# A change to a kernel

A Trainium2 kernel in raw Bass. Each change is traced through the code before it is run; then its result is given, and at the end why.

## The inputs

From the reference program:

~~~python
D_MODEL = 1024
BATCH = 1
SEQ = 1024
DEPTH = 1
DEC_BATCH = 8
DEC_SEQ = 8
PAST_LEN = 4096
PAGE_SIZE = 128
GLA_HEADS = 4
GLA_DV = D_MODEL // (2 * GLA_HEADS)
GLA_DK = GLA_DV // 2
GLA_GATE_RANK = 16
GLA_GATE_NORMALIZER = 16.0
GLA_CHUNK = 64
DIFF_HEADS = 4
DIFF_DV = D_MODEL // (2 * DIFF_HEADS)
DIFF_DH = DIFF_DV // 2
ROPE_THETA = 10000.0
Q_BLOCK = 128
_FF_RAW = -(-8 * D_MODEL // 3)
D_FF = -(-_FF_RAW // 256) * 256
PLE_DIM = 256
EPS = 1e-6
GLA_WIDTH = GLA_HEADS * GLA_DV
DIFF_WIDTH = DIFF_HEADS * DIFF_DV
MIX_WIDTH = GLA_WIDTH + DIFF_WIDTH
IN_SIZES = (GLA_HEADS * GLA_DK, GLA_HEADS * GLA_DK, GLA_WIDTH, GLA_WIDTH, GLA_GATE_RANK,
            DIFF_HEADS * 2 * DIFF_DH, DIFF_HEADS * 2 * DIFF_DH, DIFF_WIDTH)
IN_WIDTH = sum(IN_SIZES)
kernel_name = 'hybrid_gla_diffattn_step'
F32 = jnp.float32
_drawn_inputs = setup_inputs
def setup_inputs(seed: int = 0) -> dict:
    key = jax.random.key(seed)
    ks = iter(jax.random.split(key, 40))
    n_pages = PAST_LEN // PAGE_SIZE
    n_pool = (DEC_BATCH * n_pages * 5) // 4
    def nrm(shape, scale):
        return jax.random.normal(next(ks), shape, F32) * scale
    def gain(shape):
        return 1.0 + 0.05 * jax.random.normal(next(ks), shape, F32)
    perm = jax.random.permutation(next(ks), n_pool)
    page_table = perm[:DEC_BATCH * n_pages].reshape(DEC_BATCH, n_pages).astype(jnp.int32)
    return {
        'x_prompt': nrm((BATCH, SEQ, D_MODEL), 1.0),
        'x_sample': nrm((DEC_BATCH, DEC_SEQ, D_MODEL), 1.0),
        'p_prompt': nrm((DEPTH, BATCH, SEQ, PLE_DIM), 1.0),
        'p_sample': nrm((DEPTH, DEC_BATCH, DEC_SEQ, PLE_DIM), 1.0),
        'cache_k': nrm((DEPTH, n_pool, PAGE_SIZE, DIFF_HEADS, 2, DIFF_DH), 1.0),
        'cache_v': nrm((DEPTH, n_pool, PAGE_SIZE, DIFF_HEADS, DIFF_DV), 1.0),
        'state_gla': nrm((DEPTH, DEC_BATCH, GLA_HEADS, GLA_DK, GLA_DV), 1.0),
        'page_table': page_table,
        'attn_norm_g': gain((DEPTH, D_MODEL)),
        'w_in': nrm((DEPTH, D_MODEL, IN_WIDTH), D_MODEL ** -0.5),
        'w_gk2': nrm((DEPTH, GLA_GATE_RANK, GLA_HEADS * GLA_DK), GLA_GATE_RANK ** -0.5),
        'b_gk': nrm((DEPTH, GLA_HEADS * GLA_DK), 0.1),
        'q_norm_g': gain((DEPTH, DIFF_DH)),
        'k_norm_g': gain((DEPTH, DIFF_DH)),
        'lam_params': nrm((DEPTH, 4, DIFF_DH), 0.1),
        'gla_norm_g': gain((DEPTH, GLA_DV)),
        'diff_norm_g': gain((DEPTH, DIFF_DV)),
        'w_out': nrm((DEPTH, MIX_WIDTH, D_MODEL), MIX_WIDTH ** -0.5),
        'ffn_norm_g': gain((DEPTH, D_MODEL)),
        'w_ffn_gate': nrm((DEPTH, D_MODEL, D_FF), D_MODEL ** -0.5),
        'w_ffn_up': nrm((DEPTH, D_MODEL, D_FF), D_MODEL ** -0.5),
        'w_ffn_down': nrm((DEPTH, D_FF, D_MODEL), D_FF ** -0.5),
        'ple_norm_g': gain((DEPTH, D_MODEL)),
        'w_ple_gate': nrm((DEPTH, D_MODEL, D_MODEL), D_MODEL ** -0.5),
        'w_ple_proj': nrm((DEPTH, PLE_DIM, D_MODEL), PLE_DIM ** -0.5),
    }
def setup_inputs(seed=0):
    import zlib
    import numpy as np
    out = dict(_drawn_inputs(seed))
    spreads = {}
    factors = {'gla_norm_g': 3.152, 'ple_norm_g': 24.559, 'q_norm_g': 3.163, 'diff_norm_g': 3.203}
    for name, (base, spread) in spreads.items():
        noise = np.random.default_rng([zlib.crc32(name.encode()), seed]).standard_normal(out[name].shape)
        drawn = base * np.exp(spread * noise) if base else spread * noise
        out[name] = __import__('jax').numpy.asarray(drawn.astype(out[name].dtype))
    for name, factor in factors.items():
        out[name] = (out[name] * factor).astype(out[name].dtype)
    return out
~~~

## The kernel

This version passes the check below. Parts that the changes do not touch are left out, as marked.

~~~python
import math
from contextlib import ExitStack
import numpy as np
import concourse.bass as bass
from concourse import mybir
F32 = mybir.dt.float32
F32R = mybir.dt.float32r
I32 = mybir.dt.int32
ALU = mybir.AluOpType
ACT = mybir.ActivationFunctionType
AX = mybir.AxisListType
P = 128
# ... lines 13 to 15 left out
NS = DB * DS
SPAN = 364
T = 3 * SPAN
KT = D // P
# ... lines 20 to 22 left out
FF = 2816
# ... lines 24 to 29 left out
TT = NP // P + 1
# ... lines 31 to 75 left out
    m.raw, _ = m.at("w_raw", O_RAW, [P, 2, KT, P])
    m.whi, _ = m.at("w_hi", O_HL, [P, 3, KT, P], F32R)
    m.wlo, _ = m.at("w_lo", O_HL + 3 * 4096, [P, 3, KT, P], F32R)
# ... lines 79 to 101 left out
def f32(ap):
    return ap.bitcast(F32)
def spans(ap):
    return ap.rearrange("p (c n) -> p c n", n=SPAN)
def product(pe, out, whi, wlo, xhi, xlo, ks, between=()):
# ... lines 107 to 115 left out
def input_projection(nc, io, m, ps, scr, sems):
# ... lines 117 to 124 left out
    x_hi = sems("p1_x_hi")
    w_in = [sems(f"p1_w_in{u}") for u in range(2)]
    w_scaled = sems("p1_w_scaled")
    w_hi = sems("p1_w_hi")
    w_lo = sems("p1_w_lo")
    product_done = sems("p1_product_done")
    evacuated = sems("p1_evacuated")
    filled = sems("p1_filled")
    taken = sems("p1_taken")
# ... lines 134 to 149 left out
    dense, misc = ps["dense"], ps["misc"]
# ... lines 151 to 158 left out
    XT = len(fills)
# ... lines 160 to 200 left out
    with nc.Block() as block:
        @block.sync
        def _(sp):
# ... lines 204 to 210 left out
            def v_dst(t):
                new, smp = (io["new_v_prompt"], io["new_v_sample"]) if t < 4 else (scr["gv_p"], scr["gv_s"])
# ... lines 213 to 411 left out
        def _(pe):
# ... lines 413 to 452 left out
            def v_turn(t, u):
                first, second, third = turn(m.f[:, u], t * 3 + XT, (XT + 3 * u) % 2)
# ... lines 455 to 498 left out
        def _(dve):
# ... lines 500 to 509 left out
            def lo(s, slot):
                dve.wait_ge(w_hi, s + 1)
                dve.tensor_tensor(m.wlo[:, slot], m.raw[:, slot], f32(m.whi[:, slot]), ALU.subtract
                                  ).then_inc(w_lo, 1)
# ... lines 514 to 698 left out
def gla(nc, io, m, ps, scr, sems):
# ... lines 700 to 710 left out
    dense, misc = ps["dense"], ps["misc"]
# ... lines 712 to 1056 left out
NG = NPG // 4
NKV = DB * NG
LAG = NG + 1
# ... lines 1060 to 1069 left out
class Ring:
    SLOTS = 3
    def __init__(self):
# ... lines 1073 to 1079 left out
        for t in range(STEPS):
# ... lines 1081 to 1083 left out
            b, last = divmod(t - LAG - NG, NG)
# ... lines 1085 to 1091 left out
            b, last = divmod(t - NG, NG)
            if last == 0 and 0 <= b < DB:
                use(("new_s", b), "dve")
    def slot(self, key):
        return self.index[key] % self.SLOTS
    def filled(self, key):
# ... lines 1098 to 1112 left out
def attention(nc, io, m, ps, scr, sems):
# ... lines 1114 to 1134 left out
    bank = lambda n: ps["all"][:, n, :]
# ... lines 1136 to 1154 left out
    with nc.Block() as block:
# ... lines 1156 to 1289 left out
        def _(pe):
# ... lines 1291 to 1371 left out
            def turn_p(v):
                pe.wait_ge(d["exp_done"], v + 1)
                emptied(("p", v))
                for p in range(4):
                    ins = pe.transpose(ring_bank(("p", v))[:, p * P:p * P + P], m.pg[:, v % 2, p * P:p * P + P], ident)
                ins.then_inc(d["ring_filled"], 1)
# ... lines 1378 to 1432 left out
        def _(dve):
# ... lines 1434 to 1521 left out
            def take_p(v):
                dve.wait_ge(d["ring_filled"], ring.filled(("p", v)))
# ... lines 1524 to 1534 left out
            def finalize(b):
                dve.wait_ge(d["final"], b * 4 + 3)
                dve.wait_ge(d["pv_done"], NG * b + NG)
                if b:
                    dve.wait_ge(d["ring_filled"], ring.filled(("merge", b - 1)))
# ... lines 1540 to 1571 left out
KH = 4
A11, A12, A21, S3, S2, S1, A22, S4 = range(8)
UNIT_AT = (2, 5, 6, 7, 0, 1, 3, 4)
UNIT_FREE = (2, 4, 5, 7, 8, 9, 10, 11)
B11, B13, X1, B23, B21, X2, X3, X4, B22 = range(9)
PRODUCTS = ((A11, B11, 0, True), (A11, B13, 1, True), (A12, B23, 1, False), (A12, B21, 0, False),
            (A21, B13, 5, True), (A22, B23, 5, False), (S3, X3, 3, True), (S2, X2, 2, True),
            (S1, X1, 4, True), (A22, X4, 6, True), (S4, B22, 7, True))
NPROD, NUNIT, NEV = 11, 8, 9
GATE_TILES = FF // P
DOWN_GROUPS = ((0, 4), (8, 4), (16, 3))
# ... lines 1583 to 1592 stand in the diff
    names = ("w_scaled w_hi w_lo s_added product_done p1_copied evacuated h_added g_scaled u_scaled silu_done z_done z_stored "
             "x_raw x_hi x_lo ss_full rb_ln rb_done new_h_hi new_h_lo new_h_sq new_h_sum")
    s = {n: sems("p6_" + n) for n in names.split()}
    s["w_in"] = [sems(f"p6_w_in{u}") for u in range(2)]
    s["x_in"] = [sems(f"p6_x_in{n}") for n in range(7)]
    s["h_sq"], s["h_sum"] = sems("p5_h_sq"), sems("p5_h_sum")
    return s
def raw_of(m, t, unit):
    k = half_tiles(t)
    u, a = {A11: (0, 0), A12: (0, k), A21: (1, 0), A22: (1, k)}[unit]
    return m.raw[:, u, a:a + k, :]
def unit_source(m, t, unit):
    if unit in (S1, S2, S3, S4):
        return m.sraw[:, (S1, S2, S3, S4).index(unit), 0:half_tiles(t), :]
    return raw_of(m, t, unit)
def wait_raw(eng, s, t, u):
    if t < GATE_TILES:
        eng.wait_ge(s["w_scaled"], 2 * t + u + 1)
    else:
        eng.wait_ge(s["w_in"][u], 16 * (t + 1))
def unit_hi(act, m, s, t, unit):
    if t:
        act.wait_ge(s["product_done"], NPROD * (t - 1) + UNIT_FREE[unit])
    if unit in (S1, S2, S3, S4):
        act.wait_ge(s["s_added"], 4 * t + 1 + (S1, S3, S2, S4).index(unit))
    else:
        wait_raw(act, s, t, 0 if unit in (A11, A12) else 1)
    act.activation(m.uhi[unit][:, 0:half_tiles(t), :], unit_source(m, t, unit), ACT.Copy).then_inc(s["w_hi"], 1)
def unit_lo(dve, m, s, t, unit):
    dve.wait_ge(s["w_hi"], NUNIT * t + unit + 1)
    n = half_tiles(t)
    dve.tensor_tensor(m.ulo[unit][:, 0:n, :], unit_source(m, t, unit), f32(m.uhi[unit][:, 0:n, :]), ALU.subtract
                      ).then_inc(s["w_lo"], 1)
def unit_sums(dve, m, s, t):
    for u in range(2):
        wait_raw(dve, s, t, u)
    if t:
        dve.wait_ge(s["w_lo"], NUNIT * t)
# ... lines 1631 to 1637 left out
def hcols(m, k0, c, n=KH):
    return m.h[:, k0:k0 + n, c * SPAN:c * SPAN + SPAN]
def dense_memory(m):
# ... lines 1641 to 1644 left out
    both, o = m.at("rstd_and_products", O_RB, [P, 2, T])
# ... lines 1646 to 1656 left out
    m.xhi7, m.xlo7, m.xhif, m.xlof = ([parts[name, 0][:, n] for n in range(3)] + [parts[name, 1][:, n] for n in range(6)]
                                      for name in ("hi", "lo", "hi_raw", "lo_raw"))
    m.x_first = parts["hi", 0], parts["lo", 0]
    unit = KH * P * 4
# ... lines 1661 to 1671 left out
    m.hhi, o = m.at("h_hi", second, [P, KT, T], F32R)
    m.hlo, _ = m.at("h_lo", O_XL, [P, KT, T], F32R)
    m.phi, o = m.at("p_hi", O_XH, [P, 2, T], F32R)
    m.plo, o = m.at("p_lo", o, [P, 2, T], F32R)
    m.pwhi, o = m.at("w_proj_hi", o, [P, 2, KT, P], F32R)
    m.pwlo, o = m.at("w_proj_lo", o, [P, 2, KT, P], F32R)
    assert o <= O_XL, o
    o = second + KT * TB + 32
    three, o = m.at("ple_gate_and_y", o, [P, 3, T])
    m.gt, m.gp = three[:, 0], three[:, 1:3]
    m.p_in, _ = m.at("p_in", o, [P, TT, PLE])
    m.ys, o = m.at("y_stage", o, [P, 2, TT, P])
# ... lines 1684 to 1689 stand in the diff
    dve.wait_ge(s["new_h_sq"], n + 1)
    if n == 0:
        dve.tensor_copy(m.acc[:, :], last_squares(m)[0]).then_inc(s["new_h_sum"], 1)
    else:
        dve.wait_ge(s["new_h_sum"], n)
        dve.tensor_tensor(m.acc[:, :], m.acc[:, :], last_squares(m)[n], ALU.add).then_inc(s["new_h_sum"], 1)
# ... lines 1696 to 1704 stand in the diff
        act.wait_ge(s["h_sum"], n + 1 - len(squares))
    act.activation(squares[n % len(squares)], m.h[:, n], ACT.Square).then_inc(s["h_sq"], 1)
def h_sum(eng, m, s, n, squares):
    eng.wait_ge(s["h_sq"], n + 1)
    if n == 0:
        eng.tensor_copy(m.acc[:, :], squares[0]).then_inc(s["h_sum"], 1)
    else:
        eng.wait_ge(s["h_sum"], n)
        eng.tensor_tensor(m.acc[:, :], m.acc[:, :], squares[n % len(squares)], ALU.add).then_inc(s["h_sum"], 1)
def rstd_pe(pe, m, ps, s):
    for q in range(3):
        if q == 2:
            pe.wait_ge(s["rb_ln"], 1)
        pe.matmul(ps["misc"][q % 2][:, 0:SPAN], const(m, "ones"), m.acc[:, q * SPAN:q * SPAN + SPAN],
# ... lines 1719 to 1726 left out
def mixer(nc, io, m, ps, scr, sems):
# ... lines 1728 to 1730 left out
    w_in = [sems(f"p5_w_in{u}") for u in range(2)]
# ... lines 1732 to 1736 left out
    dense, misc = ps["dense"], ps["misc"]
# ... lines 1738 to 1741 left out
    last = m.a_o[0:NS, TT - 1, :]
    last_ss = m.a_ss[0:NS, TT - 1, :]
    def sync(sp):
        sp.wait_ge(os_stored, 16 * H)
        sp.dma_start(last, scr["os"]).then_inc(os_in, 16)
# ... lines 1747 to 1750 left out
        with sp.Fori(0, 3) as i:
            for u in range(2):
                sp.wait_ge(s["w_lo"], 2 * i + (u + 1))
                sp.dma_start(m.raw[:, u], w_dram[:, :, bass.ds(2 * i * P + (2 + u) * P, P)]).then_inc(w_in[u], 16)
        for u, name in enumerate(("w_ffn_gate", "w_ffn_up")):
            sp.wait_ge(s["w_lo"], 7 + u)
            sp.dma_start(m.raw[:, u], io[name].rearrange("o (k p) n -> p (o k) n", p=P)[:, :, 0:P]
                         ).then_inc(ffn_w_in[u], 16)
    def gpsimd(gp):
        def scale(u, gains, done):
            gp.tensor_tensor(m.raw[:, u], m.raw[:, u], gains.unsqueeze(2).broadcast_to([P, KT, P]), ALU.mult
                             ).then_inc(done, 1)
        with gp.Fori(1, 4) as i:
            for u in range(2):
                gp.wait_ge(w_in[u], i * 16 + 16)
# ... lines 1766 to 1769 left out
    def scalar(act):
        def hi(n, u):
            act.wait_ge(s["w_scaled"], n + 1)
            if not (isinstance(n, int) and n < 2):
                act.wait_ge(s["product_done"], n - 1)
            act.activation(m.whi[:, u], m.raw[:, u], ACT.Copy).then_inc(s["w_hi"], 1)
        def o_hi(j):
            w = tokens_of(j)
            act.wait_ge(s["o_turned"], j + 1)
            act.activation(m.xhi[:, 4:8, j * P:j * P + w], misc[j % 2].rearrange("p (h t) -> p h t", t=P)[:, :, 0:w],
                           ACT.Copy).then_inc(s["o_hi"], 1)
        def take_x(first, end):
            for n in range(first, end, 2):
                k, (c0, cn) = x_steps[n][0], CHUNKS[x_steps[n][1]]
                act.wait_ge(s["x_turned"], n + 1)
                act.activation(m.h[:, k, c0:c0 + cn], misc[0][:, 0:cn], ACT.Copy).then_inc(x_taken[0], 1)
        hi(0, 0)
        for h in range(H):
            act.activation(m.xhi[:, h], m.g[:, 4 + h], ACT.Copy).then_inc(s["g_hi"], 1)
# ... lines 1789 to 1799 left out
        hi(2, 0)
        take_x(16, 24)
        hi(3, 1)
        act.wait_ge(s["x_turned"], 24)
# ... lines 1804 to 1809 stand in the diff
                act.activation(m.x_first[0][:, 0:2, n, :], spans(m.h[:, n])[:, 0:3:2, :], ACT.Copy).then_inc(f["x_hi"], 1)
            if n == KH:
                act.wait_ge(f["x_raw"], 1)
                act.activation(m.xhi7[X1], m.xlof[X1], ACT.Copy).then_inc(f["x_hi"], 1)
            if n == KT - 2:
                for unit in (A11, A12, A21, S3):
                    unit_hi(act, m, f, 0, unit)
    def tensor(pe):
# ... lines 1818 to 1846 left out
        def dense_tile(n, u, between=()):
            pe.wait_ge(s["w_lo"], n + 1)
            if not (isinstance(n, int) and n < 2):
                pe.wait_ge(s["evacuated"], n - 1)
            product(pe, dense[u], lambda k: m.whi[:, u, k, :], lambda k: m.wlo[:, u, k, :],
                    lambda k: m.xhi[:, k, :], lambda k: m.xlo[:, k, :], range(KT), between
                    ).then_inc(s["product_done"], 1)
# ... lines 1854 to 1865 left out
    def vector(dve):
        def g_lo(h):
            dve.wait_ge(s["g_hi"], h + 1)
            dve.tensor_tensor(m.xlo[:, h], m.g[:, 4 + h], f32(m.xhi[:, h]), ALU.subtract).then_inc(s["g_lo"], 1)
        def o_lo(j):
            w = tokens_of(j)
            dve.wait_ge(s["o_hi"], j + 1)
            dve.tensor_tensor(m.xlo[:, 4:8, j * P:j * P + w],
                              misc[j % 2].rearrange("p (h t) -> p h t", t=P)[:, :, 0:w],
                              f32(m.xhi[:, 4:8, j * P:j * P + w]), ALU.subtract).then_inc(s["o_lo"], 1)
        def lo(n, u):
            dve.wait_ge(s["w_hi"], n + 1)
            dve.tensor_tensor(m.wlo[:, u], m.raw[:, u], f32(m.whi[:, u]), ALU.subtract).then_inc(s["w_lo"], 1)
# ... lines 1879 to 1884 left out
        dve.tensor_tensor(m.osqs[0:NS, :], last, last, ALU.mult).then_inc(s["o_sq"], 1)
# ... lines 1886 to 1898 left out
        def take_x(first, end):
            for n in range(first, end, 2):
                k, (c0, cn) = x_steps[n][0], CHUNKS[x_steps[n][1]]
                dve.wait_ge(s["x_turned"], n + 1)
                dve.tensor_copy(m.h[:, k, c0:c0 + cn], misc[1][:, 0:cn]).then_inc(x_taken[1], 1)
            dve.wait_ge(x_taken[0], end // 2)
            dve.wait_ge(x_taken[1], end // 2)
        def evac(n):
            dve.wait_ge(s["product_done"], n + 1)
            dve.tensor_tensor(spans(m.h[:, n]), spans(m.h[:, n]), dense[n % 2][:, :, 0:SPAN], ALU.add
                              ).then_inc(s["evacuated"], 1)
        take_x(1, 16)
        evac(0)
        lo(2, 0)
        take_x(17, 24)
        evac(1)
        lo(3, 1)
        h_sum(dve, m, s, 0, two_squares(m))
        def first_lo(n):
            dve.wait_ge(f["x_hi"], n + 1)
            dve.tensor_tensor(m.x_first[1][:, 0:2, n, :], spans(m.h[:, n])[:, 0:3:2, :],
                              f32(m.x_first[0][:, 0:2, n, :]), ALU.subtract).then_inc(f["x_lo"], 1)
        first_lo(0)
        first_lo(1)
        for n in range(2, KT):
# ... lines 1924 to 1930 stand in the diff
                dve.wait_ge(s["evacuated"], KH)
                dve.tensor_tensor(m.xlof[X1], hcols(m, 0, 1), hcols(m, 0, 0), ALU.subtract).then_inc(f["x_raw"], 1)
            if n == KH:
                dve.wait_ge(f["x_hi"], KH + 1)
                dve.tensor_tensor(m.xlo7[X1], m.xlof[X1], f32(m.xhi7[X1]), ALU.subtract).then_inc(f["x_lo"], 1)
            if n == KT - 2:
# ... lines 1937 to 1947 stand in the diff
    columns = [io[n].rearrange("o (k p) n -> p (o k) n", p=P) for n in ("w_ffn_gate", "w_ffn_up")]
    w_down = io["w_ffn_down"].rearrange("o (f p) n -> p (o f) n", p=P)
    w_ple = io["w_ple_gate"].rearrange("o (k p) n -> p (o k) n", p=P)
    z_dram = scr["z"].rearrange("f p t -> p f t")
    last = TILES - 1
# ... lines 1953 to 1955 left out
    def x_hi_count(e, slot):
        return X_HI_FIRST + 9 * e + X_HI_B[slot]
    def x_lo_count(e, slot):
        return X_HI_FIRST + 9 * e + X_LO_B[slot]
    def pair_of(t):
        i = DOWN_TILES[t - GATE_TILES][1]
        return 2 * i, 2 * i + 1
    def sync(sp):
        def load(t, u):
            sp.wait_ge(s["s_added"], 4 * t)
            sp.wait_ge(s["w_lo"], NUNIT * (t - 1) + (A12 if u == 0 else A22) + 1)
            if t < GATE_TILES:
                sp.dma_start(m.raw[:, u], columns[u][:, :, t * P:t * P + P]).then_inc(w_in[u], 16)
            elif t < TILES:
# ... lines 1970 to 1972 left out
                sp.dma_start(m.raw[:, u, 0:2 * k, :], w_down[:, f0:f0 + 2 * k, c:c + P]).then_inc(w_in[u], 16)
            else:
                sp.dma_start(m.raw[:, u], w_ple[:, :, u * P:u * P + P]).then_inc(ple_w_in[u], 16)
# ... lines 1976 to 1978 left out
        def load_x(n, dst, t, free, half, c):
            f0, k = DOWN_GROUPS[epoch(t + 1)]
            sp.wait_ge(s["product_done"], NPROD * t + free)
# ... lines 1982 to 1985 left out
        for t in range(TILES):
            new = t in before_group
# ... lines 1988 to 2005 left out
    def gpsimd(gp):
        for t in range(1, GATE_TILES):
            for u in range(2):
                gp.wait_ge(w_in[u], 16 * (t + 1))
                gp.tensor_tensor(m.raw[:, u], m.raw[:, u], gain(m, "ffn").unsqueeze(2).broadcast_to([P, KT, P]),
                                 ALU.mult).then_inc(s["w_scaled"], 1)
        for u in range(2):
            gp.wait_ge(ple_w_in[u], 16)
            gp.tensor_tensor(m.raw[:, u], m.raw[:, u], gain(m, "ple").unsqueeze(2).broadcast_to([P, KT, P]),
                             ALU.mult).then_inc(ple_w_scaled, 1)
    def scalar(act):
        def x_hi(slot, source, n=KH):
            act.activation(m.xhi7[slot][:, 0:n, :], source, ACT.Copy).then_inc(s["x_hi"], 1)
        def x_hi_sum(slot, raw):
            act.wait_ge(s["x_raw"], raw)
            x_hi(slot, m.xlof[slot])
        def z_hi(t, slot):
            e, k = epoch(t), half_tiles(t)
            n = {B11: 0, B21: 1, B13: 3, B23: 5, B22: 6}.get(slot)
            if n is not None:
                act.wait_ge(x_in[n], 16 * (e + 1))
            raw = {B13: 1, B21: 3, X3: 1, X2: 2, X1: 3, X4: 4}.get(slot)
            if raw is not None:
                act.wait_ge(s["x_raw"], X_RAW_FIRST + 4 * e + raw)
            x_hi(slot, m.xlof[slot][:, 0:k, :], k)
        def copy_p1(t):
            act.wait_ge(s["product_done"], NPROD * t + 1)
            if t:
                act.wait_ge(s["evacuated"], NEV * (t - 1) + 4)
            act.activation(m.p1, bank[0], ACT.Copy).then_inc(s["p1_copied"], 1)
# ... lines 2036 to 2038 left out
        def square(n):
            t = FIRST_OF[-1] + n // 2
            act.wait_ge(s["evacuated"], NEV * (t + 1))
            act.wait_ge(s["h_added"], 3 * (t + 1 - GATE_TILES))
# ... lines 2043 to 2055 stand in the diff
        x_hi(B22, hcols(m, 4, 1))
        rstd_act(act, m, ps, s)
        for t in range(TILES):
            new, first = t in before_group, t in FIRST_OF
            if first:
                z_hi(t, B21)
            if t:
# ... lines 2063 to 2074 stand in the diff
            if t == last:
                break
            unit_hi(act, m, s, t + 1, A11)
            unit_hi(act, m, s, t + 1, A12)
            if new:
                z_hi(t + 1, B11)
            unit_hi(act, m, s, t + 1, A21)
            unit_hi(act, m, s, t + 1, S3)
            unit_hi(act, m, s, t + 1, S2)
            if new:
                z_hi(t + 1, B13)
# ... lines 2086 to 2098 stand in the diff
            k, ev = half_tiles(t), NEV * (t - 1)
            for n, (unit, slot, b, start) in enumerate(PRODUCTS):
                if n == 0 or unit != PRODUCTS[n - 1][0]:
                    pe.wait_ge(s["w_lo"], NUNIT * t + unit + 1)
                free = {0: 2, 4: 3, 6: 5, 7: 4, 8: 7, 9: 8, 10: 9}.get(n)
                if t and free:
                    pe.wait_ge(s["evacuated"], ev + free)
                if t == 0:
                    if n == 4:
                        pe.wait_ge(mixer_done, KT)
                    pe.wait_ge(s["x_lo"], X_HI_A.get(slot, 5))
                    if n == 9:
                        pe.wait_ge(s["rb_ln"], 3)
                if t in FIRST_OF:
                    pe.wait_ge(s["x_lo"], x_lo_count(epoch(t), slot))
                if n == 3:
                    pe.wait_ge(s["p1_copied"], t + 1)
                for j in range(k):
                    for w, x in ((m.uhi, m.xhi7), (m.uhi, m.xlo7), (m.ulo, m.xhi7)):
                        ins = pe.matmul(bank[b], w[unit][:, j, :], x[slot][:, j, :],
                                        start=start and j == 0 and w is m.uhi and x is m.xhi7,
                                        stop=j == k - 1 and w is m.ulo, skip_group_check=True)
                ins.then_inc(s["product_done"], 1)
                if t == 0 and n == 7:
                    pe.wait_ge(s["h_sum"], KT)
                    rstd_pe(pe, m, ps, s)
        for t in range(TILES):
            tile(t)
    def vector(dve):
        def x_lo(slot, source, hi_count, n=KH):
            dve.wait_ge(s["x_hi"], hi_count)
            dve.tensor_tensor(m.xlo7[slot][:, 0:n, :], source, f32(m.xhi7[slot][:, 0:n, :]), ALU.subtract
                              ).then_inc(s["x_lo"], 1)
        def x_raw(slot, a, b, op, n=KH):
            dve.tensor_tensor(m.xlof[slot][:, 0:n, :], a, b, op).then_inc(s["x_raw"], 1)
        def z_raw(t, slot):
            e, n = epoch(t), half_tiles(t)
            raw = X_RAW_FIRST + 4 * e
            done = NPROD * (t - 1)
            first, second = m.xhif[B21][:, 0:n, :], m.xhif[B13][:, 0:n, :]
            b11, b21 = m.xlof[B11][:, 0:n, :], m.xlof[B21][:, 0:n, :]
            if slot == X3:
                dve.wait_ge(x_in[2], 16 * (e + 1))
                dve.wait_ge(x_in[4], 16 * (e + 1))
                dve.wait_ge(s["product_done"], done + 7)
                x_raw(X3, second, first, ALU.subtract, n)
            elif slot == X2:
                dve.wait_ge(x_in[0], 16 * (e + 1))
                dve.wait_ge(s["x_raw"], raw + 1)
                dve.wait_ge(s["product_done"], done + 8)
                x_raw(X2, m.xlof[X3][:, 0:n, :], b11, ALU.add, n)
            elif slot == X1:
                dve.wait_ge(s["product_done"], done + 9)
                x_raw(X1, first, b11, ALU.subtract, n)
            else:
                dve.wait_ge(x_in[1], 16 * (e + 1))
                dve.wait_ge(s["x_raw"], raw + 2)
                dve.wait_ge(s["product_done"], done + 10)
                x_raw(X4, m.xlof[X2][:, 0:n, :], b21, ALU.subtract, n)
        def z_lo(t, slot):
            n = half_tiles(t)
            last_use = {B11: 3, B21: 4, X3: 2, X2: 4}.get(slot)
            if last_use is not None:
                dve.wait_ge(s["x_raw"], X_RAW_FIRST + 4 * epoch(t) + last_use)
            x_lo(slot, m.xlof[slot][:, 0:n, :], x_hi_count(epoch(t), slot), n)
        def evacuate(t, product, count, out, a, b, op):
            dve.wait_ge(s["product_done"], NPROD * t + product + 1)
            if count:
                dve.wait_ge(s["evacuated"], NEV * t + count)
            dve.tensor_tensor(out, a, b, op).then_inc(s["evacuated"], 1)
# ... lines 2169 to 2182 left out
        def third_of_second(t):
            if t < GATE_TILES:
# ... lines 2185 to 2190 left out
        def common(t):
            dve.wait_ge(s["p1_copied"], t + 1)
            if t:
                dve.wait_ge(s["evacuated"], NEV * t)
# ... lines 2195 to 2200 stand in the diff
                evacuate(t, 8, 5, cols(m.u, 1), m.r7, bank[4], ALU.add)
                evacuate(t, 8, 0, m.r, m.r, bank[4], ALU.add)
            else:
                h = cols(m.h[:, pair_of(t)[1]], 1)
                evacuate(t, 8, 5, h, h, bank[4], ALU.add)
                evacuate(t, 8, 0, m.r, m.r, bank[4], ALU.add)
                dve.wait_ge(s["evacuated"], NEV * t + 6)
                dve.tensor_tensor(h, h, m.r7, ALU.add).then_inc(s["h_added"], 1)
        def bottom_left(t):
            if t < GATE_TILES:
                evacuate(t, 9, 0, cols(m.u, 0), m.r7, bank[6], ALU.subtract)
                dve.wait_ge(s["evacuated"], NEV * t + 8)
                u = m.u[:, 0:2 * SPAN]
                dve.tensor_tensor(u, u, m.rb[:, 0:2 * SPAN], ALU.mult).then_inc(s["u_scaled"], 1)
            else:
                h = cols(m.h[:, pair_of(t)[1]], 0)
                dve.wait_ge(s["h_added"], 3 * (t - GATE_TILES) + 1)
                evacuate(t, 9, 0, m.r7, m.r7, bank[6], ALU.subtract)
                dve.wait_ge(s["evacuated"], NEV * t + 8)
                dve.tensor_tensor(h, h, m.r7, ALU.add).then_inc(s["h_added"], 1)
        def top_right(t):
            if t < GATE_TILES:
                g = cols(m.gt7, 1)
                evacuate(t, 10, 7, g, m.r, bank[7], ALU.add)
                dve.wait_ge(s["evacuated"], NEV * t + 9)
                dve.tensor_tensor(g, g, cols(m.rb, 1), ALU.mult).then_inc(s["g_scaled"], 1)
            else:
                h = cols(m.h[:, pair_of(t)[0]], 1)
                evacuate(t, 10, 7, h, h, bank[7], ALU.add)
                dve.wait_ge(s["evacuated"], NEV * t + 9)
                dve.tensor_tensor(h, h, m.r, ALU.add).then_inc(s["h_added"], 1)
        def hidden(t):
            dve.wait_ge(s["silu_done"], t + 1)
# ... lines 2234 to 2241 stand in the diff
        dve.wait_ge(s["x_raw"], 2)
        x_raw(X2, m.xlof[X3], hcols(m, 0, 0), ALU.add)
        dve.wait_ge(s["x_raw"], 3)
        x_lo(X3, m.xlof[X3], X_HI_A[X3])
        x_raw(X4, m.xlof[X2], hcols(m, 4, 0), ALU.subtract)
        dve.wait_ge(s["x_raw"], 4)
        x_lo(X2, m.xlof[X2], X_HI_A[X2])
        h_sum(dve, m, s, KT - 1, two_squares(m))
        x_lo(X4, m.xlof[X4], X_HI_A[X4])
        unit_lo(dve, m, s, 0, S4)
        x_lo(B22, hcols(m, 4, 1), X_HI_A[B22])
        dve.wait_ge(s["rb_done"], 1)
        for t in range(TILES):
# ... lines 2255 to 2262 stand in the diff
                bottom_right(t - 1)
                z_lo(t, X1)
                z_lo(t, X4)
                bottom_left(t - 1)
            if t:
                top_right(t - 1)
                unit_lo(dve, m, s, t, S4)
                if t <= GATE_TILES and not first:
                    hidden(t - 1)
            if first:
                z_lo(t, B22)
# ... lines 2274 to 2283 stand in the diff
                unit_lo(dve, m, s, t + 1, S3)
                bottom_right(t)
                bottom_left(t)
                for unit in (S2, S1, A22):
                    unit_lo(dve, m, s, t + 1, unit)
                continue
            if FIRST_OF[-1] < t:
                for n in pair_of(t - 1):
                    new_sum(dve, m, s, n)
            if t < last:
                unit_sums(dve, m, s, t + 1)
# ... lines 2295 to 2306 stand in the diff
                z_lo(t + 1, B23)
                z_raw(t + 1, X4)
                continue
# ... lines 2310 to 2315 stand in the diff
            if t < last:
                unit_lo(dve, m, s, t + 1, S1)
# ... lines 2318 to 2328 stand in the diff
             "gated y_done ss_full rb_ln rb_done")
    s = {n: sems("p7_" + n) for n in names.split()}
    done = {n: sems("p6_" + n) for n in ("evacuated", "h_added", "w_lo")}
    new = {"new_" + n: sems("p6_new_" + n) for n in ("h_sq", "h_sum", "h_hi", "h_lo")}
    w_in = [sems(f"p7_w_in{u}") for u in range(2)]
    stored = [sems(f"p7_stored{u}") for u in range(2)]
    dense, misc = ps["dense"], ps["misc"]
# ... lines 2336 to 2341 stand in the diff
        sp.wait_ge(done["w_lo"], NUNIT * TILES)
        sp.wait_ge(new["new_h_sum"], 6)
        sp.dma_start(m.p_in[:, 0:TT - 1, :], io["p_prompt"].rearrange("a b (j p) d -> p (a b j) d", p=P)
                     ).then_inc(s["p_in"], 16)
        sp.dma_start(m.p_in[0:NS, TT - 1, :], io["p_sample"].rearrange("a b s d -> (a b s) d")
                     ).then_inc(s["p_in"], 16)
        for f in range(2):
            sp.wait_ge(s["w_lo"], f + 1)
            sp.dma_start(m.raw[:, f], w_proj[:, f, :].rearrange("p (n c) -> p n c", c=P)).then_inc(w_in[f], 16)
        def load(n, u):
            sp.wait_ge(s["w_lo"], n + 1)
            sp.dma_start(m.raw[:, u], w_gate[:, :, bass.ds(n * P, P)]).then_inc(w_in[u], 16)
        def store(n, u):
            sp.wait_ge(s["taken"], n * 3 + (PT + 3))
# ... lines 2356 to 2370 left out
    def gpsimd(gp):
        def scale(n, u):
            gp.wait_ge(w_in[u], n * 16 + 48)
            gp.tensor_tensor(m.raw[:, u], m.raw[:, u], gain(m, "ple").unsqueeze(2).broadcast_to([P, KT, P]),
# ... lines 2375 to 2377 left out
                scale(i, u)
    def scalar(act):
        def hi(n, u):
            act.wait_ge(s["w_scaled"], n + 1)
# ... lines 2382 to 2403 stand in the diff
            act.activation(m.gt, m.gt, ACT.Sigmoid).then_inc(s["sigmoid_done"], 1)
        with act.Fori(0, 3) as i:
            for u in range(2):
                hi(2 * i + (2 + u), u)
                sigmoid(2 * i + u)
        sigmoid(6)
        sigmoid(7)
    def tensor(pe):
# ... lines 2412 to 2422 stand in the diff
            def third(q, a, b):
                pe.wait_ge(s["taken"], n * 3 + (PT + q - 1))
                for j in range(a, b):
                    w = tokens_of(j)
                    ins = pe.transpose(misc[(u + q) % 2][0:w, (j - a) * P:(j - a) * P + P],
                                       m.gp[:, u, j * P:j * P + w], ident)
                ins.then_inc(s["filled"], 1)
            parts = [lambda q=q, a=a, b=b: third(q, a, b) for q, (a, b) in enumerate(thirds)]
            return [(3, [lambda: pe.wait_ge(s["y_done"], n + 1), parts[0]]), (5, [parts[1]]), (6, [parts[2]])]
        def tile(n, u, between=()):
            pe.wait_ge(s["w_lo"], n + 1 if n < 2 else n + 3)
# ... lines 2434 to 2440 stand in the diff
            else:
                pe.wait_ge(s["taken"], PT)
                pe.wait_ge(new["new_h_sum"], KT)
                rstd_pe(pe, m, ps, s)
                pe.wait_ge(s["pad_set"], 2)
                pe.wait_ge(s["w_lo"], 4)
            product(pe, dense[1], lambda k: proj(m.pwhi, n, k), lambda k: proj(m.pwlo, n, k),
# ... lines 2448 to 2456 stand in the diff
            for part in parts:
                part()
    def vector(dve):
# ... lines 2460 to 2483 stand in the diff
                dve.wait_ge(stored[u], 32 * uses)
            for q, (a, b) in enumerate(thirds):
                dve.wait_ge(s["filled"], n * 3 + (PT + q + 1))
                full = min(b, TT - 1)
                bank = misc[(u + q) % 2]
# ... lines 2489 to 2492 left out
                ins.then_inc(s["taken"], 1)
# ... lines 2494 to 2499 left out
        def result(n, u):
            dve.wait_ge(s["sigmoid_done"], n + 1)
            dve.wait_ge(s["proj_done"], n + 1)
            if not (isinstance(n, int) and n < 2):
                dve.wait_ge(s["filled"], n * 3 + (PT - 3))
# ... lines 2505 to 2580 left out
def step_program(nc, io):
    with ExitStack() as stack:
# ... lines 2583 to 2586 left out
        banks = stack.enter_context(nc.psum_tensor("psum", [P, 8, 512], F32))
        ps = {"all": banks, "dense": [banks[:, 3 * u:3 * u + 3, :] for u in range(2)],
              "misc": [banks[:, 6 + u, :] for u in range(2)]}
        scr = {name: nc.dram_tensor(f"scratch_{name}", shape, F32, kind="Internal").ap()
# ... lines 2591 to 2617 left out
def kernel(**inputs):
# ... lines 2619 to 2631 left out
    host.update(cache_k=a["cache_k"].reshape(POOL, PAGE, H * P), cache_v=a["cache_v"].reshape(POOL, PAGE, H * DV),
                gains=gains, consts=consts, cos=cos, sin=sin)
    nc = _bacc.Bacc("TRN2", target_bir_lowering=False, num_devices=1)
    arrays, io = {}, {}
    for name, v in host.items():
        arrays[f"in_{name}"] = np.ascontiguousarray(v)
        io[name] = nc.dram_tensor(f"in_{name}", v.shape, mybir.dt.from_np(v.dtype), kind="ExternalInput").ap()
    for name, shape, _ in _OUTS:
        io[name] = nc.dram_tensor(f"out_{name}", shape, F32, kind="ExternalOutput").ap()
# ... lines 2641 to 2643 left out
~~~

## The check

Each version is built for the chip and then run in the instruction-level simulator with its race detector on. The run must end, and the outputs must be finite and agree with the reference within bounds. A version can fail by a data race, a semaphore race, a deadlock, NaN or inf, wrong values, a read of memory that it has not written, or a refusal by the build. The simulator fills memory that was never written with NaN and refuses most reads of bytes that still belong to an earlier tile.

## Change 1, to the kernel above

~~~diff
--- before.py
+++ after.py
@@ -1583,10 +1583,10 @@
 DOWN_TILES = [(g, i) for g in range(len(DOWN_GROUPS)) for i in range(KT // 2)]
 TILES = GATE_TILES + len(DOWN_TILES)
 FIRST_OF = [GATE_TILES + g * (KT // 2) for g in range(len(DOWN_GROUPS))]
-X_HI_A = {B23: 6, B21: 7, X3: 8, X2: 9, X4: 10, B22: 11}
+X_HI_A = {B23: 7, B21: 8, X3: 9, X2: 10, X4: 11, B22: 12}
 X_HI_B = {B11: 1, B13: 2, B23: 3, B21: 4, X3: 5, X2: 6, X1: 7, X4: 8, B22: 9}
 X_LO_B = {B11: 1, B13: 2, B23: 3, B21: 4, X3: 5, X2: 6, X1: 7, X4: 8, B22: 9}
-X_HI_FIRST, X_RAW_FIRST = 11, 4
+X_HI_FIRST, X_RAW_FIRST = 12, 4
 def half_tiles(t):
     return KH if t < GATE_TILES else DOWN_GROUPS[DOWN_TILES[t - GATE_TILES][0]][1]
 def ffn_sems(sems):
@@ -1684,6 +1684,7 @@
     assert o <= END, o
 def two_squares(m):
     return m.squares
+H_ORDER = (0, 1, 4, 2, 3, 5, 6, 7)
 def last_squares(m):
     return [m.gt7, m.u] * 3 + [m.squares[0], m.gp[:, 0]]
 def new_sum(dve, m, s, n):
@@ -1696,9 +1697,11 @@
 def new_square(act, m, s, n):
     act.activation(last_squares(m)[n], m.h[:, n], ACT.Square).then_inc(s["new_h_sq"], 1)
 def new_hi(act, m, s, n):
+    n = H_ORDER[n]
     act.activation(m.hhi[:, n], m.h[:, n], ACT.Copy).then_inc(s["new_h_hi"], 1)
 def new_lo(dve, m, s, n):
     dve.wait_ge(s["new_h_hi"], n + 1)
+    n = H_ORDER[n]
     dve.tensor_tensor(m.hlo[:, n], m.h[:, n], f32(m.hhi[:, n]), ALU.subtract).then_inc(s["new_h_lo"], 1)
 def h_square(act, m, s, n, squares):
     if n >= len(squares):
@@ -1804,6 +1807,8 @@
         for n in range(KT):
             if 4 <= n + 2 < KT:
                 hi(n + 2, n % 2)
+            if n == KT - 1:
+                break
             act.wait_ge(s["evacuated"], n + 1)
             h_square(act, m, s, n, two_squares(m))
             if n < KH:
@@ -1924,7 +1929,8 @@
             evac(n)
             if n + 2 < KT:
                 lo(n + 2, n % 2)
-            h_sum(dve, m, s, n - 1, two_squares(m))
+            if n < KT - 1:
+                h_sum(dve, m, s, n - 1, two_squares(m))
             if n < KH:
                 first_lo(n)
             if n == KH - 1:
@@ -1937,11 +1943,13 @@
                 unit_sums(dve, m, f, 0)
                 for unit in (A11, A12, A21, S3):
                     unit_lo(dve, m, f, 0, unit)
+                h_sum(dve, m, s, n, two_squares(m))
     return sync, gpsimd, scalar, tensor, vector
 def ffn(nc, io, m, ps, scr, sems):
     s = ffn_sems(sems)
     w_in, x_in = s["w_in"], s["x_in"]
     mixer_done = sems("p5_evacuated")
+    mixer_products = sems("p5_product_done")
     ple_w_in = [sems(f"p7_w_in{u}") for u in range(2)]
     ple_w_scaled, ple_w_hi, ple_w_lo = sems("p7_w_scaled"), sems("p7_w_hi"), sems("p7_w_lo")
     bank = [ps["all"][:, b, 0:SPAN] for b in range(8)]
@@ -2043,13 +2051,17 @@
             if 2 <= n < 6:
                 act.wait_ge(s["new_h_sum"], n - 1)
             new_square(act, m, s, n)
+        act.wait_ge(mixer_products, KT)
+        act.wait_ge(mixer_done, KT - 1)
+        x_hi(B23, hcols(m, KH, 2, KH - 1), KH - 1)
         act.wait_ge(mixer_done, KT)
-        x_hi(B23, hcols(m, 4, 2))
+        act.activation(m.xhi7[B23][:, KH - 1:KH, :], hcols(m, KT - 1, 2, 1), ACT.Copy).then_inc(s["x_hi"], 1)
         x_hi(B21, hcols(m, 4, 0))
         x_hi_sum(X3, 2)
         copy_p1(0)
         for unit in (S2, S1, A22):
             unit_hi(act, m, s, 0, unit)
+        h_square(act, m, s, KT - 1, two_squares(m))
         x_hi_sum(X2, 3)
         x_hi_sum(X4, 4)
         unit_hi(act, m, s, 0, S4)
@@ -2063,12 +2075,10 @@
                 unit_hi(act, m, s, t, S4)
                 copy_p1(t)
             if first:
-                for slot in (X3, X2, X1, X4):
+                for slot in (X3, X2, X1, X4, B22):
                     z_hi(t, slot)
             if 1 <= t <= GATE_TILES:
                 silu(t - 1)
-            if first:
-                z_hi(t, B22)
             if FIRST_OF[-1] < t:
                 for n in pair_of(t - 1):
                     square(n)
@@ -2086,13 +2096,12 @@
                 z_hi(t + 1, B23)
             unit_hi(act, m, s, t + 1, S1)
             unit_hi(act, m, s, t + 1, A22)
-        for u in range(2):
-            act.wait_ge(ple_w_scaled, u + 1)
-            act.wait_ge(s["product_done"], NPROD * last + 8 + u)
-            act.activation(m.whi[:, u], m.raw[:, u], ACT.Copy).then_inc(ple_w_hi, 1)
-        act.wait_ge(s["product_done"], NPROD * last + 9)
-        for n in range(3):
+        for n in range(6):
+            act.wait_ge(s["product_done"], NPROD * last + (5, 5, 5, 9, 9, 9)[n])
             new_hi(act, m, s, n)
+            if n >= 3 and n < 5:
+                act.wait_ge(ple_w_scaled, n - 2)
+                act.activation(m.whi[:, n - 3], m.raw[:, n - 3], ACT.Copy).then_inc(ple_w_hi, 1)
     def tensor(pe):
         pe.wait_ge(mixer_done, KT - 1)
         def tile(t):
@@ -2195,6 +2204,7 @@
             if t > GATE_TILES:
                 dve.wait_ge(s["h_added"], 3 * (t - GATE_TILES))
             evacuate(t, 7, 0, m.r, m.p1, bank[2], ALU.add)
+        def common_7(t):
             evacuate(t, 7, 4, m.r7, m.r, bank[3], ALU.add)
         def bottom_right(t):
             if t < GATE_TILES:
@@ -2234,8 +2244,11 @@
             dve.wait_ge(s["u_scaled"], t + 1)
             dve.tensor_tensor(m.u, m.gt7, m.u, ALU.mult).then_inc(s["z_done"], 1)
         dve.wait_ge(mixer_done, KT)
+        x_lo(B23, hcols(m, KH, 2, KH - 1), X_HI_A[B23] - 1, KH - 1)
+        dve.wait_ge(s["x_hi"], X_HI_A[B23])
+        dve.tensor_tensor(m.xlo7[B23][:, KH - 1:KH, :], hcols(m, KT - 1, 2, 1), f32(m.xhi7[B23][:, KH - 1:KH, :]),
+                          ALU.subtract).then_inc(s["x_lo"], 1)
         x_raw(X3, hcols(m, 4, 1), hcols(m, 0, 1), ALU.subtract)
-        x_lo(B23, hcols(m, 4, 2), X_HI_A[B23])
         x_lo(B21, hcols(m, 4, 0), X_HI_A[B21])
         for unit in (S2, S1, A22):
             unit_lo(dve, m, s, 0, unit)
@@ -2255,8 +2268,8 @@
             new, first = t in before_group, t in FIRST_OF
             if first:
                 z_lo(t, B21)
-                common(t - 1)
-                for unit in (S2, S1, A22):
+                common_7(t - 1)
+                for unit in (S3, S2, S1, A22):
                     unit_lo(dve, m, s, t, unit)
                 z_lo(t, X3)
                 z_lo(t, X2)
@@ -2274,10 +2287,12 @@
             third(t)
             top_left(t)
             if first:
-                for unit in (A11, A12, A21):
-                    unit_lo(dve, m, s, t + 1, unit)
+                unit_lo(dve, m, s, t + 1, A11)
                 third_of_second(t)
                 common(t)
+                unit_lo(dve, m, s, t + 1, A12)
+                unit_lo(dve, m, s, t + 1, A21)
+                common_7(t)
                 if t == GATE_TILES:
                     hidden(t - 1)
                 unit_sums(dve, m, s, t + 1)
@@ -2295,12 +2310,30 @@
                 unit_lo(dve, m, s, t + 1, A11)
                 unit_lo(dve, m, s, t + 1, A12)
             third_of_second(t)
+            if t == last:
+                for n in (0, 1):
+                    dve.wait_ge(s["product_done"], NPROD * t + 6)
+                    new_lo(dve, m, s, n)
+                common(t)
+                common_7(t)
+                dve.wait_ge(s["product_done"], NPROD * t + 8)
+                new_lo(dve, m, s, 2)
+                bottom_right(t)
+                for n in (3, 4):
+                    dve.wait_ge(s["product_done"], NPROD * t + 9)
+                    new_lo(dve, m, s, n)
+                bottom_left(t)
+                dve.wait_ge(s["product_done"], NPROD * t + 10)
+                dve.wait_ge(ple_w_hi, 1)
+                dve.tensor_tensor(m.wlo[:, 0], m.raw[:, 0], f32(m.whi[:, 0]), ALU.subtract).then_inc(ple_w_lo, 1)
+                new_lo(dve, m, s, 5)
+                break
             if t < last:
                 unit_lo(dve, m, s, t + 1, A21)
             if new:
                 z_raw(t + 1, X3)
                 z_raw(t + 1, X2)
-                unit_lo(dve, m, s, t + 1, S3)
+                common(t)
                 z_raw(t + 1, X1)
                 z_lo(t + 1, B11)
                 z_lo(t + 1, B13)
@@ -2310,6 +2343,7 @@
             if t < last:
                 unit_lo(dve, m, s, t + 1, S3)
             common(t)
+            common_7(t)
             if t < last:
                 unit_lo(dve, m, s, t + 1, S2)
             bottom_right(t)
@@ -2318,11 +2352,9 @@
             bottom_left(t)
             if t < last:
                 unit_lo(dve, m, s, t + 1, A22)
-        dve.wait_ge(ple_w_hi, 1)
-        dve.wait_ge(s["product_done"], NPROD * last + 10)
-        dve.tensor_tensor(m.wlo[:, 0], m.raw[:, 0], f32(m.whi[:, 0]), ALU.subtract).then_inc(ple_w_lo, 1)
         top_right(last)
-        new_lo(dve, m, s, 0)
+        dve.wait_ge(ple_w_hi, 2)
+        dve.tensor_tensor(m.wlo[:, 1], m.raw[:, 1], f32(m.whi[:, 1]), ALU.subtract).then_inc(ple_w_lo, 1)
     return sync, gpsimd, scalar, tensor, vector
 def embedding(nc, io, m, ps, scr, sems):
     names = ("w_scaled w_hi w_lo p_in p_hi pad_set filled taken gate_done proj_done gate_scaled sigmoid_done "
@@ -2336,6 +2368,9 @@
     ident = const(m, "ident")
     thirds = [(0, 3), (3, 6), (6, 9)]
     PT = 6
+    def p_bank(n):
+        width = 4 * P if n < 4 else NS
+        return ps["all"][:, (5, 3, 4, 6, 7, 7)[n], (n == 5) * NS:(n == 5) * NS + width]
     w_gate = io["w_ple_gate"].rearrange("o (k p) n -> p (o k) n", p=P)
     w_proj = io["w_ple_proj"].rearrange("o (f p) n -> p (o f) n", p=P)
     def sync(sp):
@@ -2382,22 +2417,20 @@
             if not (isinstance(n, int) and n < 2):
                 act.wait_ge(s["gate_done"], n - 1)
             act.activation(m.whi[:, u], m.raw[:, u], ACT.Copy).then_inc(s["w_hi"], 1)
-        for n in range(3, KT):
-            if n == 6:
-                act.wait_ge(done["evacuated"], NEV * TILES)
-                act.wait_ge(done["h_added"], 3 * (TILES - GATE_TILES))
+        act.wait_ge(done["evacuated"], NEV * TILES)
+        act.wait_ge(done["h_added"], 3 * (TILES - GATE_TILES))
+        for n in (6, 7):
             new_hi(act, m, new, n)
-        for n in (6, 7):
-            new_square(act, m, new, n)
         act.preload_act_table_set("natural_log_exp_and_others")
         for n in range(PT):
             c0, cn = CHUNKS[n // 2]
             act.wait_ge(s["filled"], n + 1)
-            act.activation(m.phi[:, n % 2, c0:c0 + cn], misc[n % 2][:, 0:cn], ACT.Copy).then_inc(s["p_hi"], 1)
-            if n == 2:
-                for f in range(2):
-                    act.wait_ge(w_in[f], 32)
-                    act.activation(m.pwhi[:, f], m.raw[:, f], ACT.Copy).then_inc(s["w_hi"], 1)
+            act.activation(m.phi[:, n % 2, c0:c0 + cn], p_bank(n), ACT.Copy).then_inc(s["p_hi"], 1)
+        for n in (6, 7):
+            new_square(act, m, new, n)
+        for f in range(2):
+            act.wait_ge(w_in[f], 32)
+            act.activation(m.pwhi[:, f], m.raw[:, f], ACT.Copy).then_inc(s["w_hi"], 1)
         rstd_act(act, m, ps, s)
         def sigmoid(n):
             act.wait_ge(s["gate_scaled"], n + 1)
@@ -2412,11 +2445,10 @@
         def turn_p(n):
             if n == 0:
                 pe.wait_ge(s["p_in"], 32)
-            if n >= 2:
-                pe.wait_ge(s["taken"], n - 1)
+            pe.wait_ge(done["evacuated"], NEV * (TILES - 1) + (3, 5, 7, 8, 9, 9)[n])
             for j in ((0, 1, 2, 3), (4, 5, 6, 7), (8,))[n // 2]:
                 w = tokens_of(j)
-                ins = pe.transpose(misc[n % 2][:, j % 4 * P:j % 4 * P + w],
+                ins = pe.transpose(p_bank(n)[:, j % 4 * P:j % 4 * P + w],
                                    m.p_in[0:w, j, n % 2 * P:n % 2 * P + P], ident[0:w, 0:w])
             ins.then_inc(s["filled"], 1)
         def turn(n, u):
@@ -2434,7 +2466,7 @@
             if n:
                 pe.wait_ge(s["gate_scaled"], n)
             product(pe, dense[0], lambda k: m.whi[:, u, k, :], lambda k: m.wlo[:, u, k, :],
-                    lambda k: m.hhi[:, k, :], lambda k: m.hlo[:, k, :], range(KT), between
+                    lambda k: m.hhi[:, k, :], lambda k: m.hlo[:, k, :], H_ORDER if n == 0 else range(KT), between
                     ).then_inc(s["gate_done"], 1)
             if n:
                 pe.wait_ge(s["gated"], n)
@@ -2448,9 +2480,10 @@
                     lambda k: m.phi[:, k, :], lambda k: m.plo[:, k, :], range(2)).then_inc(s["proj_done"], 1)
         def proj(w, n, k):
             return w[:, k, n, :]
+        for n in range(PT):
+            turn_p(n)
         pe.wait_ge(new["new_h_lo"], 1)
-        tile(0, 0, [(k, [lambda k=k: pe.wait_ge(new["new_h_lo"], k + 2)] * (k + 1 < KT)
-                     + [lambda k=k: turn_p(k - 1)] * (1 <= k <= PT)) for k in range(KT)])
+        tile(0, 0, [(k, [lambda k=k: pe.wait_ge(new["new_h_lo"], k + 2)]) for k in range(KT - 1)])
         for n in range(1, KT):
             tile(n, n % 2, turn(n - 1, 1 - n % 2))
         for _, parts in turn(7, 1):
@@ -2460,24 +2493,21 @@
         def lo(n, u):
             dve.wait_ge(s["w_hi"], n + 1 if isinstance(n, int) and n < 2 else n + 3)
             dve.tensor_tensor(m.wlo[:, u], m.raw[:, u], f32(m.whi[:, u]), ALU.subtract).then_inc(s["w_lo"], 1)
-        for n in range(1, KT):
+        for n in (6, 7):
             new_lo(dve, m, new, n)
-        lo(1, 1)
-        for n in (6, 7):
-            new_sum(dve, m, new, n)
-        dve.wait_ge(new["new_h_sum"], KT)
         dve.memset(f32(m.phi[:, :, NP + NS:T]), 0.0).then_inc(s["pad_set"], 1)
         dve.memset(f32(m.plo[:, :, NP + NS:T]), 0.0).then_inc(s["pad_set"], 1)
         for n in range(PT):
             c0, cn = CHUNKS[n // 2]
             dve.wait_ge(s["p_hi"], n + 1)
-            dve.tensor_tensor(m.plo[:, n % 2, c0:c0 + cn], misc[n % 2][:, 0:cn], f32(m.phi[:, n % 2, c0:c0 + cn]),
+            dve.tensor_tensor(m.plo[:, n % 2, c0:c0 + cn], p_bank(n), f32(m.phi[:, n % 2, c0:c0 + cn]),
                               ALU.subtract).then_inc(s["taken"], 1)
-            if n == 2:
-                for f in range(2):
-                    dve.wait_ge(s["w_hi"], f + 3)
-                    dve.tensor_tensor(m.pwlo[:, f], m.raw[:, f], f32(m.pwhi[:, f]), ALU.subtract
-                                      ).then_inc(s["w_lo"], 1)
+        for n in (6, 7):
+            new_sum(dve, m, new, n)
+        dve.wait_ge(new["new_h_sum"], KT)
+        for f in range(2):
+            dve.wait_ge(s["w_hi"], f + 3)
+            dve.tensor_tensor(m.pwlo[:, f], m.raw[:, f], f32(m.pwhi[:, f]), ALU.subtract).then_inc(s["w_lo"], 1)
         dve.wait_ge(s["rb_done"], 1)
         def stage(n, u, uses=None):
             if uses is not None:
~~~

### Trace

1. Hunks in order.
- X_HI_A and X_HI_FIRST move up by one.
- H_ORDER permutes new_hi and new_lo.
- Mixer: ACT drops the n=7 square, and DVE reorders h_sum.
- ffn start: B23 is split into 3+1 chunks, and h_square(7) arrives.
- `silu` follows B22.
- Last tile: six new_hi are interleaved with whi.
- common is split into common and common_7, and S3 moves.
- Last-tile DVE order is new, and wlo[:,1] moves in.
- Embedding: p_bank uses banks 5,3,4,6,7,7. Squares, sums and pwhi move later, and turn_p moves before tile(0).

2. x_hi counts. The mixer leaves 4 first copies plus X1 = 5. The 3-chunk B23 gives 6, the single chunk 7, B21 8, X3 9, X2 10, X4 11, B22 12. DVE takes B23 with waits 6 and 7, and its x_lo values match. PE product 2 waits `X_HI_A.get(slot, 5)` = 7, so both parts exist. Epoch counts start at 12. Closed.

3. Is xhi7[B23] written while the mixer still reads that memory? `act.wait_ge(mixer_products, KT)` demands all 8 products. mixer_done 7 covers h[4..6], and the last chunk waits for 8. DVE waits mixer_done 8 first. Closed.

4. h_sum. DVE sums 0, then n=2..6 sum 1..5, and the n=6 block sums 6. The ffn sums 7. ACT h_square(7) waits h_sum >= 6, so squares[1], last used by sum 5, is free. ACT h_square(6) waits 5, met by sum 4. The `break` at n=7 skips no `hi`, since hi stops at n=5. No cycle.

5. common split. Evacuation 4 writes m.r from p1 and bank 2, and evacuation 5 (`evacuate(t, 7, 4, ...)`) reads bank 3. PE frees bank 2 at 4 and bank 3 at 5: unchanged. For a new tile t, common(t) precedes z_raw X1, and the next trip does common_7(t), then S3, S2, S1, A22. w_lo still rises A11, A12, A21, S3, so NUNIT*t+unit+1 stays true. common(t) needs product 8 of t, whose weights and x parts DVE finished earlier; no cycle. copy_p1(t+1) waits NEV*t+4, after p1's reader.

6. First tile, t=22: DVE does A11, third_of_second, common, A12, A21, common_7. Product 8 needs S2 and X2 of tile 22, split earlier in that trip. ACT's A12 does not depend on DVE's delayed A12. Closed.

7. Can B22 before silu(21) deadlock, if its z load sat behind the store of z(21)? The sync lines are left out. However DVE already performs `z_lo(t, B22)` before hidden(21), before and after the change, and that needs x_in[6] through ACT. A load behind that store would already have hung. Closed.

8. Last-tile overlays. T=1092 makes each chunk 4368 bytes, and a slot of 4 spans is 5824. Three slots are 17472 and six are 34944 = KT*4368. The layout lines are partly left out; a reading that fits puts the later six lo slots at O_XL. hlo[0] and hlo[1] touch B23 and B21, free at 6; the wait is 6. hlo[4] lies in X3, free at 7; the wait is 8. hlo[2] and hlo[3] touch B21 and X2, free at 8; the wait is 9. hlo[5] touches X3 and X4, free at 10; the wait is 10. With hhi over the first hi and lo slots, hhi[1] needs 5, hhi[4] less, and hhi[2] and hhi[3] need X1 at 9: the waits 5, 5, 5, 9, 9, 9 fit. This supports the order but does not prove the base addresses.

9. Are the values final? The last tile alters h[6] and h[7]. h[4] and h[5] are finished before squares 4 and 5 on ACT, which wait evacuated and h_added. new_hi(2) reads h[4] after them. new_hi(6) and new_hi(7) wait for NEV*TILES and every h_added. Tile 0's product uses H_ORDER with w_lo-style waits k+2 in positional order, so each k meets its own chunk.

10. whi[:,0] is written after product 9 and whi[:,1] too, each after its ple_w_scaled. wlo[:,0] waits product 10. wlo[:,1] follows top_right(last), which waits 11, and `ple_w_hi, 2`. The p7 semaphores share names, so values 1 and 2 replace the removed lo(1,1).

11. Removed wait: new_h_sum 8 before the phi memset. new_lo(6) and new_lo(7) need new_hi(6) and new_hi(7), hence all ffn evacuations, hence all products. phi and plo are free. Could squares[0], now written after phi, overlap phi? Mixer squares coexist with m.xhi and m.xlo under the products, and phi through pwlo end at or below O_XL (33856 bytes from O_XH). The two cannot share bytes if xhi fills that area. Its allocation line is left out.

12. p_in waits new_h_sum 6 and w_lo NUNIT*TILES. Both are met within the last tile, without PE's embedding work, so turn_p before tile(0) has no cycle.

13. p_bank. Banks 5, 3, 4, 6, 7 free at evacuations 3, 5, 7, 8, 9, exactly the tuple. Widths are 512 or 64 fp32. Dense[0] starts after the 9th evacuation. `pe.wait_ge(s["taken"], PT)` protects banks 3 to 7 before dense[1] and rstd.

14. Bank 7 holds n=4 at columns 0:64 and n=5 at 64:128. After turn_p(4), filled=5 releases ACT's read while turn_p(5) waits only evacuated 9. No printed edge orders the PE write against that read. DVE's n=4 read is likewise unordered with it. The bytes are disjoint, so it is no byte race, but the Trainium skill says different engines on one bank and quadrant at once collide. In time, the two single transposes are adjacent on PE, while ACT must first finish copying n=0..3 of 512 columns, so actual overlap is improbable. ACT reading n=5 beside DVE reading n=4 is a closer meeting, reads only.

15. Forecast: counts, units and buffer reuse close on the printed lines. The riskiest new access is turn_p(5) into bank 7 beside the n=4 reads. Disjoint columns close the byte overlap, and ACT's queue of four larger copies makes a PE meeting unlikely, but nothing orders the bank. A pass is somewhat more likely, and a bank conflict is the first alternative.

Verdict before the run: it passes the check (chance of passing: 66 in 100).

### Result

The version failed with a data race.

~~~text
PsumBankConflict: PSUM bank conflict (core 0): Activation READ(psum) and the earlier PE WRITE(psum) both use PSUM bank 7, partitions 0-31, and nothing orders them: the earlier instruction is PE instruction #10392 and engine Activation is only synchronized with PE instructions through #10391.
Prior Instruction I-25403 :  PE Matmult wait:S[p6_evacuated]>=306 out=[dt.float32@psum_set+3648:[[4096, 128], [1, 64]]] in=[dt.float32@consts_49_set:[[1122, 64], [1, 64]], dt.float32@p_in_164_set+2176:[[2304, 64], [1, 128]]] start_tensor_calc=True stop_tensor_calc=True is_transpose=True tile_size=(64, 128) tile_position=(0, 0)  update:S[p7_filled]++1
Current Instruction I-19742 : ACT Activation wait:S[p7_filled]>=5 out=[dt.float32r@p_hi_159_set+1024:[[2184, 128], [1, 64]]] in=[dt.float32@psum_set+3584:[[4096, 128], [1, 64]], 0, 1, 0] func=ActivationFunctionType.Copy  update:S[p7_p_hi]++1
~~~

## Trying a fix

Step 14 found it: PE #10392, I-25403, is `turn_p(5)` at psum_set+3648, bank 7; I-19742 is ACT's n=4 read at +3584, released by `p7_filled` 5. ACT must await fill 6, then DVE's fifth `taken` before its n=5 read, closing both meetings without stalling PE.

~~~diff
--- before.py
+++ after.py
@@ -2425,5 +2425,7 @@
         for n in range(PT):
             c0, cn = CHUNKS[n // 2]
-            act.wait_ge(s["filled"], n + 1)
+            act.wait_ge(s["filled"], n + 1 if n < PT - 2 else PT)
+            if n == PT - 1:
+                act.wait_ge(s["taken"], PT - 1)
             act.activation(m.phi[:, n % 2, c0:c0 + cn], p_bank(n), ACT.Copy).then_inc(s["p_hi"], 1)
         for n in (6, 7):
~~~

Both bank 7 transposes now precede either read. DVE's n=4 read follows through `p_hi` 5, and ACT's n=5 read follows that DVE read through `taken` 5. PE fills all six without awaiting either reader, and DVE reaches `taken` 5 on ACT's first five copies, so no cycle appears. No increment count changes. The remaining risk is a fault later in the embedding's new order, especially an overlay whose address is left out. Chance of passing: 82 in 100.

The patched version passed the check.

The run confirms that the check accepts both waits together; neither was tested alone, and the patched version was not run on a chip. The patch cures the fault: it orders both bank 7 pairs. It gives up the overlap of ACT's n=4 copy with `turn_p(5)` and of ACT's n=5 copy with DVE's n=4 subtract. The second pair could instead be ordered at DVE's `p_hi` wait.

## Why change 1 failed

The rule comes from the message: two engines on one PSUM bank and the same partitions must be ordered by a semaphore. Disjoint columns do not help on a chip either. The Trainium skill's PSUM page says different engines colliding in one bank and quadrant raise `PSUM_COLLISION`, and colliding reads mostly get wrong data. Harm needs an actual overlap in time (not run).

The kernel before the change alternated `misc[n % 2]`, and `pe.wait_ge(s["taken"], n - 1)` held each refill until DVE had finished with that bank.

The trace in hindsight. Step 14 found the exact pair, then dismissed it: "actual overlap is improbable". It let adjacent transposes on PE and four earlier ACT copies stand in for an order. The step had itself written "No printed edge orders the PE write against that read", which decides the case on every schedule.

The same step played down ACT's n=5 read beside DVE's n=4 read as "reads only". The Trainium skill's PSUM page includes reads against reads, and the patched version orders that pair as well.

Step 13 compared the bank tuple only with the ffn evacuations before it and the later users held by `taken`; neither orders bank 7's two users, n=4 and n=5, against each other. Step 15 then ranked a proven missing edge as a mere possibility and forecast a pass. The evacuation counts of step 13 and the 33856 bytes of step 11 hold.

To carry over. When a change packs two tiles into one PSUM bank on the same 32-partition quadrant, look for an order through semaphores, direct or by a chain of waits, between each engine's access to one half and every other engine's access to the other half, reads against reads included. Neither disjoint columns nor likely timing replaces that order.
